# A change to a kernel

A Trainium2 kernel in Tile. Each change is traced through the code before it is run; then its result is given, and at the end why.

## The inputs

From the reference program:

~~~python
D_MODEL = 1024
BATCH = 1
SEQ = 256
DEPTH = 1
DEC_BATCH = 1
DEC_SEQ = 1024
PAST_LEN = 512
GRID_W = 64
D_BRANCH = 512
D_POOL = D_BRANCH
POOL_WINDOWS = (2, 4, 8, 16)
N_POOL_GROUPS = 4
POOL_GROUP = D_POOL // N_POOL_GROUPS
D_SGU = D_BRANCH
N_SGU_GROUPS = 4
SGU_GROUP = D_SGU // N_SGU_GROUPS
CHUNK = 128
D_MLSTM = D_BRANCH
N_MLSTM_HEADS = 4
HEAD_DIM = D_MLSTM // N_MLSTM_HEADS
MLSTM_CHUNK = 64
N_BRANCH = 3
D_FF = 4 * D_MODEL
EPS = 1e-6
IN_WIDTHS = (D_POOL, D_SGU, D_SGU, D_MLSTM, D_MLSTM, D_MLSTM, D_MLSTM, 4 * N_MLSTM_HEADS)
D_IN = D_POOL + 2 * D_SGU + 4 * D_MLSTM + 4 * N_MLSTM_HEADS + N_BRANCH * D_MODEL
kernel_name = "hybrid_pool_sgu_mlstm_diffusion_step"
_drawn_inputs = setup_inputs
def setup_inputs(seed: int = 0) -> dict:
    key = jax.random.key(seed)
    ks = jax.random.split(key, 25)
    f32 = jnp.float32
    H, Dh, D = N_MLSTM_HEADS, HEAD_DIM, D_MODEL
    def nrm(k, shape, s):
        return jax.random.normal(k, shape, f32) * s
    f_bias = 3.0 + 3.0 * jnp.linspace(0.0, 1.0, H, dtype=f32)
    b_i = nrm(ks[12], (DEPTH, 2 * H), 0.1)
    b_f = jnp.tile(f_bias, 2)[None, :] + nrm(ks[13], (DEPTH, 2 * H), 0.1)
    return {
        "x_prompt": nrm(ks[0], (BATCH, SEQ, D), 1.0),
        "x_sample": nrm(ks[1], (DEC_BATCH, DEC_SEQ, D), 1.0),
        "state_C": nrm(ks[2], (DEC_BATCH, DEPTH, 2, H, Dh, Dh), 0.1),
        "state_n": nrm(ks[3], (DEC_BATCH, DEPTH, 2, H, Dh), 0.1),
        "state_m": 1.0 + nrm(ks[4], (DEC_BATCH, DEPTH, 2, H), 0.5),
        "c": nrm(ks[5], (DEC_BATCH, D), 1.0),
        "c_ctx": nrm(ks[6], (D,), 1.0),
        "w_ada": nrm(ks[7], (DEPTH, D, 6 * D), 0.5 * D ** -0.5),
        "b_ada": nrm(ks[8], (DEPTH, 6 * D), 0.01),
        "g_norm1": 1.0 + nrm(ks[9], (DEPTH, D), 0.05),
        "g_norm2": 1.0 + nrm(ks[10], (DEPTH, D), 0.05),
        "w_in": nrm(ks[11], (DEPTH, D, D_IN), D ** -0.5),
        "b_gates": jnp.concatenate([b_i, b_f], axis=-1),
        "w_pool": nrm(ks[14], (DEPTH, N_POOL_GROUPS, POOL_GROUP, POOL_GROUP), POOL_GROUP ** -0.5),
        "pool_scale": 1.0 + nrm(ks[15], (DEPTH, D_POOL), 0.1),
        "g_sgu": 1.0 + nrm(ks[16], (DEPTH, D_SGU), 0.05),
        "w_sgu": nrm(ks[17], (DEPTH, N_SGU_GROUPS, CHUNK, CHUNK), CHUNK ** -0.5),
        "b_sgu": 1.0 + nrm(ks[18], (DEPTH, N_SGU_GROUPS, CHUNK), 0.1),
        "g_mlstm": 1.0 + nrm(ks[19], (DEPTH, D_MLSTM), 0.05),
        "w_branch": nrm(ks[20], (DEPTH, N_BRANCH, D_BRANCH, D), D_BRANCH ** -0.5),
        "w_out": nrm(ks[21], (DEPTH, D, D), D ** -0.5),
        "w_ff1": nrm(ks[22], (DEPTH, D, D_FF), D ** -0.5),
        "w_ff2": nrm(ks[23], (DEPTH, D_FF, D), D_FF ** -0.5),
        "g_final": 1.0 + nrm(ks[24], (D,), 0.05),
    }
def setup_inputs(seed=0):
    import zlib
    import numpy as np
    out = dict(_drawn_inputs(seed))
    spreads = {}
    factors = {'state_C': 5.62,
     'state_n': 8.0,
     'state_m': 8.0,
     'pool_scale': 3.369,
     'g_sgu': 5.996,
     'b_sgu': 3.218,
     'g_mlstm': 23.32,
     'g_norm2': 4.325}
    for name, (base, spread) in spreads.items():
        noise = np.random.default_rng([zlib.crc32(name.encode()), seed]).standard_normal(out[name].shape)
        drawn = base * np.exp(spread * noise) if base else spread * noise
        out[name] = __import__('jax').numpy.asarray(drawn.astype(out[name].dtype))
    for name, factor in factors.items():
        out[name] = (out[name] * factor).astype(out[name].dtype)
    return out
~~~

## The kernel

This version passes the check below. Parts that the changes do not touch are left out, as marked.

~~~python
from contextlib import ExitStack
import concourse.bass as bass
import concourse.tile as tile
from concourse import mybir
from concourse._compat import with_exitstack
F32 = mybir.dt.float32
F32R = mybir.dt.float32r
AF = mybir.ActivationFunctionType
ALU = mybir.AluOpType
PSUM = bass.MemoryType.PSUM
DRAM = bass.MemoryType.DRAM
P = 128
D = 1024
KT = D // P
NSAMP = 1024
T = 1280
NT = T // P
GROUPS = ((0, 512), (512, 512), (1024, 256))
H = 4
# ... lines 20 to 25 left out
NTMP, NRAW, NHL = 5, 2, 3
POOL_LO = (2, 5)
I_XP, I_SU, I_Q, I_K, I_V, I_O, I_BR = 0, 4, 8, 12, 16, 20, 24
C_COND, C_BA, C_G1, C_G2, C_PS, C_GS, C_GM, NCOLS = 0, 16, 32, 40, 48, 52, 56, 60
class Pinned:
    def __init__(self, tc, eng):
        self.tc, self.eng = tc, eng
    def __getattr__(self, op):
        def run(*args, **kw):
            return self.tc.keep_in_program_order(getattr(self.eng, op)(*args, **kw))
        return run
@with_exitstack
def hybrid_step(
    ctx: ExitStack,
    tc: tile.TileContext,
    xs, cols, consts, sel8, w_ada, b_ada, w_in, w_sv, w_gate, bg, m0, w_branch, w_out,
    w_ff1, w_ff2, w_pool, w_sgu, b_sgu, pcnt, state, gfin,
    y_out, st_out, m_out,
):
    nc = tc.nc
    engines = nc.vector, nc.scalar, nc.gpsimd, nc.tensor
    V, A, G, PE = engines
    SP = nc.sync
# ... lines 49 to 55 stand in the diff
    def slot(name, dt=F32R):
        return sp.tile([P, 512], dt, tag="s", name=name)
    def tmp(name, dt=F32):
        return tp.tile([P, 512], dt, tag="t", name=name)
    def ps_mm(name):
        return pp.tile([P, 512], F32, tag="mm", name=name, bufs=3)
    def ps_sd(name):
        return pp.tile([P, 512], F32, tag="sd", name=name, bufs=5)
    def small(shape, name, bufs=4):
        return cp.tile(shape, F32, tag=f"sm{shape[-1]}", name=name, bufs=bufs)
    def fetch_w(src, name):
        raw = wp.tile([P, 1024], F32, tag="raw", name=f"raw_{name}")
        SP.dma_start(raw, src)
        return raw
    def load_w(src, name, raw=None, eng=V):
        raw = fetch_w(src, name) if raw is None else raw
        hi = wp.tile([P, 1024], F32R, tag="hi", name=f"hi_{name}", bufs=NHL)
        lo = wp.tile([P, 1024], F32R, tag="lo", name=f"lo_{name}", bufs=NHL)
        A.copy(hi, raw)
        eng.tensor_tensor(lo, raw, hi.bitcast(F32), ALU.subtract)
        return hi, lo
    def split_pair(name):
        parts = []
        for g in (0, 1):
            hi, lo = slot(f"{name}h{g}"), slot(f"{name}l{g}")
# ... lines 81 to 84 left out
    def split_part(name, g):
        if g < 2:
            return slot(f"{name}h{g}"), slot(f"{name}l{g}")
        c = slot(f"{name}c")
        return c[:, 0:256], c[:, 256:512]
    def put_split(part, val):
        hi, lo = part
        V.tensor_copy(hi, val)
        V.tensor_tensor(lo, val, hi.bitcast(F32), ALU.subtract)
    def dense(ps, w, acts, g, ks=range(KT)):
        n = GROUPS[g][1]
        whi, wlo = w
        for k in ks:
            ahi, alo = acts[k][g]
            s = slice(k * P, (k + 1) * P)
            PE.matmul(ps[:, :n], whi[:, s], ahi, start=k == 0, stop=False)
            PE.matmul(ps[:, :n], whi[:, s], alo, start=False, stop=False)
            PE.matmul(ps[:, :n], wlo[:, s], ahi, start=False, stop=k == KT - 1)
    def rstd_of(ssq, n, name):
        r = small([P, 16], f"rs_{name}")
        V.tensor_scalar(r[:, :n], ssq, 1.0 / n_of[name[0]], EPS, ALU.mult, ALU.add)
# ... lines 106 to 109 left out
    shl = cp.tile([P, KT, 4], F32R, name="shl")
    z = cp.tile([P, 10 * D], F32, name="z")
    cp.tile([P, 24], F32, name="pad1")
    cst = cp.tile([P, 3 * P + 2], F32, name="cst")
    SP.dma_start(ccol, cols)
    SP.dma_start(cst, consts)
    ident = cst[:, 0:P]
    masks = (cst[:, P : 2 * P], cst[:, 2 * P : 3 * P])
    neghalf = cp.tile([P, 16], F32, name="neghalf")
    V.memset(neghalf, -0.5)
# ... lines 120 to 125 stand in the diff
    for i in range(4):
        SP.dma_start(xt[i], xs[i])
    def norm_rows(x, n, name):
        sq = small([P, 2], f"sq_{name}")
        for hf in (0, 1):
            junk = tmp(f"junk_{name}{hf}")
            A.activation(junk, x[:, hf * 512 : hf * 512 + 512], AF.Square, accum_out=sq[:, hf : hf + 1])
        s1 = small([P, 1], f"s1_{name}")
        V.tensor_tensor(s1, sq[:, 0:1], sq[:, 1:2], ALU.add)
        return rstd_of(s1, 1, name)
    def transpose_cols(src, g, k, name):
        ps = ps_sd(f"pt_{name}{g}_{k}")
        for i in range(GROUPS[g][1] // P):
            PE.transpose(ps[:, i * P : (i + 1) * P], src[i][:, k * P : (k + 1) * P], ident)
        return ps
    def modulate_cols(dst, ps, g, k, a, sh, name):
        n, j = GROUPS[g][1], 1 if g == 2 else 0
        val = tmp(f"val_{name}{g}_{k}")
        A.activation(val[:, :n], ps[:, :n], AF.Identity, bias=sh[:, k, j : j + 1], scale=a[:, k, j : j + 1])
        part = split_part(f"{name}{k}", g)
        put_split(part, val[:, :n])
# ... lines 147 to 162 left out
    scond = cp.tile([P, KT, 2], F32, name="scond")
# ... lines 164 to 173 left out
    uT = [[] for _ in range(KT)]
    mrows = [wp.tile([P, 1024], F32, tag=t, name=f"mrow_{t}", bufs=NHL) for t in ("hi", "lo")]
    pms, los = {}, []
    def mod_split(b, ks=range(KT), behind=2):
# ... lines 178 to 180 left out
        for k in ks:
# ... lines 182 to 186 left out
            while los and (k == KT - 1 or los[0][0] <= k - behind):
                k2, w2 = los.pop(0)
                PE.matmul(pm[0:4, :], sh0[:, k2, :], w2, start=False, stop=k2 == KT - 1)
    def mod_cols(b):
        half = b % 2
        kk = slice(half * 4, half * 4 + 4)
# ... lines 193 to 198 left out
        dst = sh1 if b < 2 else a1
# ... lines 200 to 202 left out
    V, A, G, PE = (Pinned(tc, e) for e in engines)
# ... lines 204 to 248 left out
    V, A, G, PE = engines
    wgh = wp.tile([P, KT, 100], F32R, tag="hi", name="wg_hi", bufs=NHL)
    wgl = wp.tile([P, KT, 100], F32R, tag="lo", name="wg_lo", bufs=NHL)
    for i in range(2):
        ks = slice(4 * i, 4 * i + 4)
# ... lines 254 to 257 left out
    for g in (1, 2):
        scale_rows(g)
        t0, n = GROUPS[g]
# ... lines 261 to 270 left out
    for g in range(3):
        t0, n = GROUPS[g]
        pg = ps_sd(f"pg{g}")
        for k in range(KT):
            ahi, alo = uT[k][g]
# ... lines 276 to 285 left out
    A.activation(z2, z2, AF.Exp, scale=-1.0)
# ... lines 287 to 299 left out
    for lo_, hi_, smp in ((0, NSAMP, True), (NSAMP, T, False)):
# ... lines 301 to 331 left out
    A.activation(z5, z3, AF.Exp, scale=-1.0)
# ... lines 333 to 335 left out
    for qi, src in enumerate((zi, z5, z4)):
        pc = ps_sd(f"pc{qi}")
# ... lines 338 to 343 left out
    dsel = tmp("dsel")[0:R36, 0:160].rearrange("p (q j c) -> p q j c", q=2, j=8)
    for qi, src in enumerate((dec, mprev)):
        V.tensor_tensor(
            dsel[:, qi], src.unsqueeze(1).to_broadcast([R36, 8, NT]),
            sel[0:36, :].unsqueeze(2).to_broadcast([R36, 8, NT]), ALU.mult)
    ones36 = tmp("ones36")[0:R36, 0:P]
    V.memset(ones36, 1.0)
    pd = ps_sd("pd")
# ... lines 352 to 356 left out
    for g in range(3):
        t0, n = GROUPS[g]
        r = slot(f"rhl{g}")
        V.memset(r.bitcast(F32), 0.0)
        V.tensor_copy(r[0:36, :n], z2[:, t0 : t0 + n])
        V.tensor_tensor(r[64:100, :n], z2[:, t0 : t0 + n], r[0:36, :n].bitcast(F32), ALU.subtract)
        rhl.append(r)
# ... lines 364 to 389 stand in the diff
            G.tensor_tensor(acc[j][0:1, :], acc[j][0:1, :], bt, ALU.add)
            G.dma_start(scr_mod[j : j + 1, b * 512 : (b + 1) * 512], acc[j][0:1, :])
    knat = z[:, 0:1280].rearrange("p (c t) -> p c t", t=P)
    vaug = z[:, 1280:2570].rearrange("p (c t) -> p c t", t=129)
    vs = z[:, 2570:5150].rearrange("p (c d t) -> p c d t", d=2, t=129)
    S = z[:, 5150:7730].rearrange("p (c d t) -> p c d t", d=2, t=129)
    so = z[:, 7730:9010]
    hn2 = [z[:, 9010 + i * 512 : 9522 + i * 512].rearrange("p (c t) -> p c t", t=P) for i in range(2)]
    def proj(idx, name, evict, eng=V):
        w, ps = begun.pop(name, (None, None))
        w = w or load_w(w_in[idx], name, eng=eng)
        for g in range(3):
            if ps is None or g > 0:
                ps = ps_mm(f"p_{name}{g}")
                dense(ps, w, uT, g)
            evict(g, ps)
    def head_proj(h):
        tiles = {}
        kq = slot(f"kq{h}", F32)
        for nm, idx, sc in (("k", I_K, float(P) ** -0.5), ("v", I_V, 1.0), ("q", I_Q, 1.0)):
            lst = tiles[nm] = []
# ... lines 411 to 420 left out
    def head(h, kT, vT, qT):
        for g in range(3):
            t0, n = GROUPS[g]
# ... lines 424 to 456 left out
        def ev_o(g, ps):
            t0, n = GROUPS[g]
            A.activation(so[:, t0 : t0 + n], ps[:, :n], AF.Sigmoid)
        ssq = small([P, 16], f"ssq{h}")
        for g in range(3):
            t0, n = GROUPS[g]
# ... lines 463 to 468 left out
            pw, qw = [], []
# ... lines 470 to 515 left out
            part = [tmp(f"yc{h}_{g}_{i}", F32R)[:, :n] for i in range(2)]
# ... lines 517 to 527 left out
    for q in range(2):
        wq = [load_w(w_sv[q, hf], f"sv{q}_{hf}", eng=G) for hf in range(2)]
        for i in range(NT):
# ... lines 531 to 534 left out
            for k in range(KT):
                whi, wlo = wq[k // 4]
# ... lines 537 to 544 left out
    V.reduce_sum(vs1, vsq, axis=mybir.AxisListType.X)
# ... lines 546 to 551 left out
    for gi, win in reversed(list(enumerate(POOL_WINDOWS))):
# ... lines 553 to 574 left out
        def winsum(src, dst, lo_, hi_, at, eng=V):
            w, left, right = 2, 1, 0
# ... lines 577 to 586 left out
            for a, b, l, r_ in reversed(need):
                eng.tensor_tensor(at(dst, a, b), at(src, a - l, b - l), at(src, a + r_, b + r_), ALU.add)
                src, dst = dst, src
            return src
        ca = winsum(A1, A2, 8, 72, lambda t, a, b: t[:, :, a:b], G)
        A.copy(B1[:, 8:24, :], ca[:, :, 8:72])
        rb_ = winsum(B1, B2, 8, 24, lambda t, a, b: t[:, a:b, :])
        V.tensor_tensor(
            rb_[:, 8:24, :], rb_[:, 8:24, :],
            pinv[:, 0:NSAMP].rearrange("p (r c) -> p r c", c=GRID_W), ALU.mult)
        ce = winsum(E1, E2, 8, 264, lambda t, a, b: t[:, a:b], G)
        G.tensor_tensor(ce[:, 8:264], ce[:, 8:264], pinv[:, NSAMP:], ALU.mult)
        for g in range(3):
            t0, n = GROUPS[g]
            if g < 2:
                src = rb_[:, 8 + g * 8 : 16 + g * 8, :].rearrange("p r c -> p (r c)")
            else:
                src = ce[:, 8:264]
            (G if g == 2 else V).tensor_tensor(xp[g][:, :n], src, xp[g][:, :n], ALU.subtract)
            ps = ps_sd(f"pp{gi}_{g}")
            PE.matmul(ps[:, :n], wpt[:, gi, :], xp[g][:, :n], start=True, stop=True)
            part = [tmp(f"ya{gi}_{g}_{i}", F32R)[:, :n] for i in range(2)]
            sc = ccol[:, C_PS + gi : C_PS + gi + 1]
            A.activation(part[0], ps[:, :n], AF.Copy, scale=sc)
# ... lines 611 to 621 stand in the diff
            t0, n = GROUPS[g]
            ncn = n // P
            ps = ps_sd(f"mx{ci}_{g}")
            for c in range(ncn):
                PE.matmul(
                    ps[:, c * P : (c + 1) * P], vn[t0 // P + c][:, ci * P : (ci + 1) * P], wst[:, ci, :],
                    start=True, stop=True)
            mt = tmp(f"mt{ci}_{g}")
            V.scalar_tensor_tensor(
# ... lines 631 to 680 stand in the diff
                    V.tensor_tensor(sg[:, :n], pb[:, :n], sg[:, :n], ALU.mult)
                    V.tensor_tensor(mg(d, g), mg(d, g), sg[:, :n], ALU.add)
    mT = [[] for _ in range(KT)]
    for g in range(3):
        for k in range(KT):
            part = split_part(f"m{k}", g)
            A.copy(part[0], mg(k, g))
            V.tensor_tensor(part[1], mg(k, g), part[0].bitcast(F32), ALU.subtract)
            mT[k].append(part)
    for i in range(NT):
        G.dma_start(xt[i], xs[i])
    def bcast_rows(off, name):
        tl = []
        for j in range(2):
            for hf in range(2):
                t = slot(f"{name}{j}{hf}", F32)
                G.dma_start(t, scr_mod[j : j + 1, off + hf * 512 : off + (hf + 1) * 512].partition_broadcast(P))
                tl.append(t)
        return tl
    gt1 = bcast_rows(0, "gt1")
    a2 = cp.tile([P, KT, 2], F32, name="a2")
    sh2 = cp.tile([P, KT, 2], F32, name="sh2")
    for j in range(2):
        G.dma_start(sh2[:, :, j], scr_mod[j, D : 2 * D].rearrange("(k p) -> p k", p=P))
        G.dma_start(a2[:, :, j], scr_mod[j, 2 * D : 3 * D].rearrange("(k p) -> p k", p=P))
    g2v = ccol[:, C_G2 : C_G2 + 8].unsqueeze(2).to_broadcast([P, 8, 2])
    V.scalar_tensor_tensor(a2, a2, 1.0, g2v, ALU.add, ALU.mult)
    raw2 = [[None] * KT for _ in range(2)]
# ... lines 709 to 715 stand in the diff
        V.reduce_sum(fs, fsq[:, tiles[0] : tiles[-1] + 1, :], axis=mybir.AxisListType.X)
        r = rstd_of(fs, len(tiles), f"f{g}")
        j = 1 if g == 2 else 0
        for qt in range(4):
# ... lines 720 to 726 stand in the diff
                    A.activation(v, xv, AF.Copy, scale=r[:, ii : ii + 1])
                else:
                    V.tensor_scalar(v, xv, r[:, ii : ii + 1], None, ALU.mult)
                xn.append(v)
            for kk in range(2):
                k = qt * 2 + kk
                ps = ps_sd(f"pt2{g}_{k}")
                for ii in range(n // P):
                    PE.transpose(ps[:, ii * P : (ii + 1) * P], xn[ii][:, kk * P : (kk + 1) * P], ident)
                if g == 2:
                    c = slot(f"u2{k}c")
                    u2c[k] = hi, lo = c[:, 0:256], c[:, 256:512]
                    A.activation(ps[:, :n], ps[:, :n], AF.Identity, bias=sh2[:, k, j : j + 1], scale=a2[:, k, j : j + 1])
                    V.tensor_copy(hi, ps[:, :n])
                    V.tensor_tensor(lo, ps[:, :n], hi.bitcast(F32), ALU.subtract)
                    continue
                rf = raw2[g][k] = slot(f"u2r{k}_{g}", F32)
                A.activation(rf, ps[:, :n], AF.Identity, bias=sh2[:, k, j : j + 1], scale=a2[:, k, j : j + 1])
                if g == 0 or k >= 4:
                    hi, lo = slot(f"u2h{k}_{g}"), slot(f"u2l{k}_{g}")
                    V.tensor_copy(hi, rf)
                    V.tensor_tensor(lo, rf, hi.bitcast(F32), ALU.subtract)
                    u2s[f"B{1 + k // 4}{1 + g}", k % 4] = hi, lo
# ... lines 750 to 762 stand in the diff
                    PE.matmul(ps[:, :256], mh[:, o : o + P], wlo[:, s], start=False, stop=k == KT - 1)
                gt = gt1[(2 if g == 2 else 0) + q // 2][:, (q % 2) * 256 : (q % 2) * 256 + 256]
                V.tensor_tensor(ps[:, :256], ps[:, :256], gt, ALU.mult)
                xq = xt[i][:, q * 256 : (q + 1) * 256]
                V.tensor_tensor(xq, xq, ps[:, :256], ALU.add)
# ... lines 768 to 899 stand in the diff
            A.dma_start(scr_h[fp][:, 0, :], a1)
            A.dma_start(scr_h[fp][:, 2, :], b1)
            A.dma_start(scr_h[fp][:, 3, :], b2)
            at = slice(fp % 4 * P, fp % 4 * P + P)
            A.dma_start(scr_c[0][fp // 4][:, :, at], self.hc.rearrange("p (q c) -> p q c", c=P))
            for s1, s2, s3, s4, x11, x12, x21, x22 in ((c1, c2, c3, c4, ca1, cb1, ca2, cb2), (x1, x2, a2_, x4, a1, b1, a2_, b2)):
                V.tensor_tensor(s1, x21, x22, ALU.add)
                V.tensor_tensor(s2, s1, x11, ALU.subtract)
                V.tensor_tensor(s3, x11, x21, ALU.subtract)
                V.tensor_tensor(s4, x12, s2, ALU.subtract)
            G.dma_start(scr_c[1][fp // 4][:, :, at], sc.rearrange("p (q c) -> p q c", c=P))
            for i, t in enumerate((x1, x2, a2_, x4)):
                G.dma_start(scr_s[fp][:, i, :], t)
    def second_sums(fp):
        q = [zs(16 + i) for i in range(4)]
        for r in range(2):
            SP.dma_start(zs(16 + 2 * r, 2), w_ff2[2 * fp + r])
        b11, b12, b21, b22 = q
        for out, x, y in ((b11, b12, b11), (b12, b22, b12), (b22, b22, b11), (b21, b22, b21)):
# ... lines 919 to 940 stand in the diff
    ctx.enter_context(pb)
    q2 = pb.enter_context(tc.tile_pool(name="q2", bufs=1, reuse_waits="tile"))
    p2 = pb.enter_context(tc.tile_pool(name="p2", bufs=8, space=PSUM, reuse_waits="tile"))
    gt2 = []
    for j in range(2):
        for hf in range(2):
            t = q2.tile([P, 512], F32, name=f"gt2{j}{hf}")
            G.dma_start(t, scr_mod[j : j + 1, 3 * D + hf * 512 : 3 * D + (hf + 1) * 512].partition_broadcast(P))
            gt2.append(t)
    gf = [q2.tile([P, 512], F32, name=f"gf{hf}") for hf in range(2)]
    for hf in range(2):
        G.dma_start(gf[hf], gfin[0:1, hf * 512 : hf * 512 + 512].partition_broadcast(P))
    R1, R2 = (0, 1, 2, 3, 8), (4, 5, 6, 7, 9)
    acc = {nm: [q2.tile([P, 512], F32, name=f"acc{nm}{j}") for j in range(5)] for nm in "UW"}
    PRODUCTS = {
        1: (scr_h, 0, 0, (0, 0)), 2: (scr_h, 2, 0, (1, 0)), 3: (scr_s, 3, 1, (1, 1)), 4: (scr_h, 3, 0, 2),
        5: (scr_s, 0, 1, 0), 6: (scr_s, 1, 1, 3), 7: (scr_s, 2, 1, 1),
    }
    FREE = (0, 2, 16, 18, 12, 14, 4, 6, 8, 10)
    def split2(raw, room):
        hi, lo = room("h"), room("l")
        A.copy(hi, raw)
        V.tensor_tensor(lo, raw, hi.bitcast(F32), ALU.subtract)
        return hi, lo
# ... lines 965 to 972 stand in the diff
                return (first4 if fp < 1 else six)(f"r{i}_{fp}{x}")
            return q2.tile([P, 512], F32R, tag=f"r{x}", name=f"r{i}_{fp}{x}", bufs=NFP)
        return split2(raw, room)
    def left(src, i, fp):
        raw = zs(FREE[fp] + 1) if n_ == 0 and fp < len(FREE) else first4(f"l{i}_{fp}r", F32)
        SP.dma_start(raw, src)
        def room(x):
            if n_ == 0 and fp < 3:
                return (first4, six, ring)[fp](f"l{i}_{fp}{x}")
            return (six if x == "h" else ring)(f"l{i}_{fp}{x}")
        return split2(raw, room)
    def left_context(part, at, i, j):
        raw = tmp2(f"c{i}_{j}r")
        SP.dma_start(raw, scr_c[part][j][:, at, :])
        return split2(raw, lambda x: q2.tile([P, 512], F32R, tag=f"c{x}", name=f"c{i}_{j}{x}", bufs=4))
    def gated_add(t, tok, hf):
        gt = gt2[(2 if tok >= 8 else 0) + hf]
        xs_ = xt[tok][:, hf * 512 : hf * 512 + 512]
        V.tensor_tensor(t, t, gt, ALU.mult)
# ... lines 992 to 1003 left out
        A.activation(x0, x0, AF.Copy, scale=r)
# ... lines 1005 to 1038 left out
    for n_, i in enumerate((1, 2, 6, 7, 4, 5, 3)):
        scr, at, part, cols_ = PRODUCTS[i]
# ... lines 1041 to 1052 left out
        for fp in range(NFP):
            src = scr_t[fp][:, cols_, :] if isinstance(cols_, int) else w_ff2[2 * fp + cols_[0], :, cols_[1] * 512 : cols_[1] * 512 + 512]
# ... lines 1055 to 1140 left out
def kernel(**inputs):
# ... lines 1142 to 1147 left out
    for name in _INS:
        arrays[f"in_{name}"] = a[name]
        args.append(nc.dram_tensor(f"in_{name}", a[name].shape, mybir.dt.from_np(a[name].dtype), kind="ExternalInput").ap())
    for shape, name in _OUTS:
        args.append(nc.dram_tensor(f"out_{name}", shape, F32, kind="ExternalOutput").ap())
# ... lines 1153 to 1161 left out
~~~

## The check

Each version is built for the chip and then run in the instruction-level simulator with its race detector on. The run must end, and the outputs must be finite and agree with the reference within bounds. A version can fail by a data race, a semaphore race, a deadlock, NaN or inf, wrong values, a read of memory that it has not written, or a refusal by the build. The simulator fills memory that was never written with NaN and refuses most reads of bytes that still belong to an earlier tile. Tile gives a tile its slot at its first write; tiles of one tag take their slots in the order in which the code first writes them, while other ready work may be reordered; a deadlock over slots is found when the kernel is built.

## Change 1, to the kernel above

~~~diff
--- before.py
+++ after.py
@@ -49,7 +49,7 @@
     cp = ctx.enter_context(tc.tile_pool(name="cp", bufs=1))
     dp = ctx.enter_context(tc.tile_pool(name="dp", bufs=1, space=DRAM))
     pa, pw = ExitStack(), ExitStack()
-    sp = pa.enter_context(tc.tile_pool(name="sp", bufs=60))
+    sp = pa.enter_context(tc.tile_pool(name="sp", bufs=58))
     wp = pw.enter_context(tc.tile_pool(name="wp", bufs=NRAW))
     tp = pw.enter_context(tc.tile_pool(name="tp", bufs=NTMP))
     pp = pa.enter_context(tc.tile_pool(name="pp", bufs=3, space=PSUM))
@@ -120,6 +120,7 @@
     a1 = cp.tile([P, KT, 2], F32, name="a1")
     sh1 = cp.tile([P, KT, 2], F32, name="sh1")
     scr_ya = dp.tile([2, H, P, T], F32, name="scr_ya")
+    scr_yb = dp.tile([2, H, P, T], F32, name="scr_yb")
     scr_yc = dp.tile([2, H, P, T], F32, name="scr_yc")
     scr_mod = dp.tile([2, 4 * D], F32, name="scr_mod")
     xt = [z[:, i * D : (i + 1) * D] for i in range(NT)]
@@ -364,26 +365,20 @@
     selr = cp.tile([100, 8], F32R, name="selr")
     V.tensor_copy(selr, sel)
     macc = []
-    def mod_piece(i):
-        b, kk = i // 4, i % 4
-        if kk == 0:
-            macc[:] = [tmp(f"acc{b}_{j}") for j in range(2)]
+    def mod_piece(i, raw):
+        b, k = i // 8, i % 8
+        if k == 0:
+            macc[:] = [tmp2(f"acc{b}_{j}") for j in range(2)]
         acc = macc
-        wa = wp.tile([P, 2, 512], F32, tag="raw", name=f"wb{b}_{kk}")
-        SP.dma_start(
-            wa, w_ada[kk * 2 * P : (kk + 1) * 2 * P, 2048 + b * 512 : 2048 + (b + 1) * 512]
-            .rearrange("(k p) c -> p k c", p=P))
-        for k2 in range(2):
-            k = kk * 2 + k2
-            for j in range(2):
-                if k == 0:
-                    V.tensor_scalar(acc[j], wa[:, k2, :], scond[:, k, j : j + 1], None, ALU.mult)
-                else:
-                    V.scalar_tensor_tensor(
-                        acc[j], wa[:, k2, :], scond[:, k, j : j + 1], acc[j], ALU.mult, ALU.add)
-        if kk < 3:
+        SP.dma_start(raw, w_ada[k * P : (k + 1) * P, 2048 + b * 512 : 2048 + (b + 1) * 512])
+        for j in range(2):
+            if k == 0:
+                V.tensor_scalar(acc[j], raw, scond[:, k, j : j + 1], None, ALU.mult)
+            else:
+                V.scalar_tensor_tensor(acc[j], raw, scond[:, k, j : j + 1], acc[j], ALU.mult, ALU.add)
+        if k < 7:
             return
-        bt = tmp(f"bt{b}")[0:1, :]
+        bt = tmp2(f"bt{b}")[0:1, :]
         G.dma_start(bt, b_ada[0:1, 2048 + b * 512 : 2048 + (b + 1) * 512])
         for j in range(2):
             G.partition_all_reduce(acc[j], acc[j], P, bass.bass_isa.ReduceOp.add)
@@ -611,11 +606,33 @@
             V.scalar_tensor_tensor(part[1], ps[:, :n], sc, part[0].bitcast(F32), ALU.mult, ALU.subtract)
             for i in range(2):
                 A.dma_start(scr_ya[i, gi, :, t0 : t0 + n], part[i].bitcast(F32))
+    def zs(i, n=1):
+        return z[:, i * 512 : (i + n) * 512]
+    SUMS = {"T1": "B11", "T3": "B12", "T2": "B22", "T4": "B21"}
+    def quarter_sums(raw):
+        for kk in range(4):
+            b11, b21, b12, b22 = raw["B11"][kk], raw["B21"][kk], raw["B12"][kk], raw["B22"][kk]
+            if raw is u_raw:
+                for t, k, g in ((b11, kk, 0), (b12, kk, 1), (b22, kk + 4, 1), (b21, kk + 4, 0)):
+                    hi, lo = uT[k][g]
+                    V.tensor_tensor(t, hi.bitcast(F32), lo.bitcast(F32), ALU.add)
+            for out, x, y in ((b11, b12, b11), (b12, b22, b12), (b22, b22, b11), (b21, b22, b21)):
+                V.tensor_tensor(out, x, y, ALU.subtract)
+    def split_sum(dst, raw, nm):
+        for kk in range(4):
+            t = raw[SUMS[nm]][kk]
+            if nm == "T2" and kk < 3:
+                hi, lo = (six(f"t2{i}{kk}") for i in "hl")
+            else:
+                hi, lo = slot(f"{nm}h{kk}"), slot(f"{nm}l{kk}")
+            A.copy(hi, t)
+            V.tensor_tensor(lo, t, hi.bitcast(F32), ALU.subtract)
+            dst[nm, kk] = hi, lo
+    u_raw = {nm: [zs(i + kk) for kk in range(4)] for nm, i in (("B21", 0), ("B22", 4), ("B12", 8), ("B11", 12))}
     wst = z[:, 9216:9728].rearrange("p (g c) -> p g c", c=P)
     bst = z[:, 9728:10240].rearrange("p (g c) -> p g c", c=P)
     SP.dma_start(wst, w_sgu)
     SP.dma_start(bst, b_sgu.partition_broadcast(P))
-    ys = []
     for ci in range(4):
         mix = []
         for g in range(3):
@@ -631,50 +648,184 @@
                 chunks(mt[:, :n]), chunks(ps[:, :n]), ccol[:, C_GS + ci : C_GS + ci + 1],
                 bst[:, ci, :].unsqueeze(1).to_broadcast([P, ncn, P]), ALU.mult, ALU.add)
             mix.append(mt)
-        parts = []
         def ev_su(g, ps):
-            n = GROUPS[g][1]
+            t0, n = GROUPS[g]
             V.tensor_tensor(mix[g][:, :n], mix[g][:, :n], ps[:, :n], ALU.mult)
             part = split_part(f"yb{ci}", g)
             put_split(part, mix[g][:, :n])
-            parts.append(part)
+            for i in range(2):
+                A.dma_start(scr_yb[i, ci, :, t0 : t0 + n], part[i].bitcast(F32))
         proj(I_SU + ci, f"su{ci}", ev_su)
-        ys.append(parts)
+        if ci == 0:
+            quarter_sums(u_raw)
+    pw.close()
+    edge = ctx.enter_context(tc.tile_pool(name="edge", bufs=1, side="right"))
+    edge.tile([P, 120], F32, name="pad2")
+    q1 = ctx.enter_context(tc.tile_pool(name="q1", bufs=1, side="right", reuse_waits="tile"))
+    def first4(name, dt=F32R):
+        return q1.tile([P, 512], dt, tag="e", name=name, bufs=4)
+    def six(name):
+        return q1.tile([P, 512], F32R, tag="th", name=name, bufs=6)
+    def ring(name, dt=F32R):
+        return q1.tile([P, 512], dt, tag="w", name=name, bufs=7)
+    def tmp2(name, dt=F32):
+        return q1.tile([P, 512], dt, tag="s", name=name, bufs=6)
+    def split(raw, name, room=ring):
+        hi, lo = room(f"{name}h"), room(f"{name}l")
+        A.copy(hi, raw)
+        V.tensor_tensor(lo, raw, hi.bitcast(F32), ALU.subtract)
+        return hi, lo
+    def load_half(src, name):
+        raw = first4(f"raw_{name}", F32)
+        SP.dma_start(raw, src)
+        hi, lo = six(f"hi_{name}"), ring(f"lo_{name}")
+        A.copy(hi, raw)
+        V.tensor_tensor(lo, raw, hi.bitcast(F32), ALU.subtract)
+        return hi, lo
+    def product(ps, w, right, ks=range(4), first=True, end=True):
+        whi, wlo = w
+        for k in ks:
+            s = slice(k % 4 * P, k % 4 * P + P)
+            ahi, alo = right(k)
+            PE.matmul(ps, whi[:, s], ahi, start=first and k == ks[0], stop=False)
+            PE.matmul(ps, whi[:, s], alo, start=False, stop=False)
+            PE.matmul(ps, wlo[:, s], ahi, start=False, stop=end and k == ks[-1])
+    class Pair:
+        def __init__(self, name, n, weights, raw, quad, right, context, eng):
+            self.name, self.n, self.right_, self.uc, self.eng = name, n, right, context, eng
+            self.a1, self.a2, self.b1, self.b2 = (zs(quad + i) for i in range(4))
+            self.rooms = {0: (first4,) * 4, 1: (ring, ring, ring, first4)}.get(n, (first4, first4, ring, ring))
+            self.raw = []
+            for f in range(2):
+                r = zs(raw + 2 * f, 2)
+                SP.dma_start(r, weights[f])
+                self.raw += [r[:, 0:512], r[:, 512:1024]]
+        def prod(self, w, nm):
+            ps = ps_sd(f"f{nm}_{self.name}")
+            product(ps, w, lambda k: self.right_[nm, k])
+            return ps
+        def context(self, f, w, half, first):
+            o = self.pc[:, f * 256 : f * 256 + 256]
+            product(o, w, lambda k: self.uc[k], range(half * 4, half * 4 + 4), first=first, end=not first)
+            if not first:
+                self.context_done(self.hc[:, f * 256 : f * 256 + 256], o)
+        def begin(self):
+            a11, a12, a21, a22 = self.raw
+            self.w11 = split(a11, f"a11_{self.name}", self.rooms[0])
+            ps = self.prod(self.w11, "B11")
+            A.copy(self.a1, ps)
+            A.copy(self.a2, ps)
+            self.w12 = split(a12, f"a12_{self.name}", self.rooms[1])
+            ps = self.prod(self.w12, "B21")
+            V.tensor_tensor(self.a1, self.a1, ps, ALU.add)
+            self.done(self.a1)
+        def contexts(self):
+            a11, a12, a21, a22 = self.raw
+            self.pc = ps_mm(f"fc{self.name}")
+            self.hc = tmp2(f"hc{self.name}")
+            self.context(0, self.w11, 0, True)
+            self.context(0, self.w12, 1, False)
+            self.context(1, split(a21, f"a21_{self.name}", self.rooms[2]), 0, True)
+            self.w22 = split(a22, f"a22_{self.name}", self.rooms[3])
+            self.context(1, self.w22, 1, False)
+        def rest(self):
+            a11, a12, a21, a22 = self.raw
+            for out, x, y, op in (
+                (a22, a21, a22, ALU.add), (a21, a11, a21, ALU.subtract), (a11, a22, a11, ALU.subtract),
+                (a12, a12, a11, ALU.subtract),
+            ):
+                self.eng.tensor_tensor(out, x, y, op)
+            ps = self.prod(self.w22, "T4")
+            A.copy(self.b2, ps)
+            ps = self.prod(split(a11, f"s2_{self.name}"), "T2")
+            V.tensor_tensor(self.a2, self.a2, ps, ALU.add)
+            ps = self.prod(split(a21, f"s3_{self.name}"), "T3")
+            V.tensor_tensor(self.b1, self.a2, ps, ALU.add)
+            ps = self.prod(split(a22, f"s1_{self.name}"), "T1")
+            V.tensor_tensor(self.a2, self.a2, ps, ALU.add)
+            V.tensor_tensor(self.b2, self.b1, self.b2, ALU.subtract)
+            V.tensor_tensor(self.b1, self.b1, ps, ALU.add)
+            self.done(self.b2)
+            self.done(self.b1)
+            self.b1, self.b2 = self.b2, self.b1
+            ps = self.prod(split(a12, f"s4_{self.name}"), "B22")
+            V.tensor_tensor(self.a2, self.a2, ps, ALU.add)
+            self.done(self.a2)
+    ORDER = (1, 0, 2)
+    scr_g = [[dp.tile([P, T], F32, name=f"scr_g{r}_{d}") for d in range(KT)] for r in range(3)]
+    class GatePair(Pair):
+        def done(self, t):
+            A.activation(t, t, AF.Sigmoid)
+        def context_done(self, t, ps):
+            A.activation(t, ps, AF.Sigmoid)
+        def store(self, r, d):
+            for f, (t1, t2) in enumerate(((self.a1, self.a2), (self.b1, self.b2))):
+                dst = scr_g[r][d + f]
+                A.dma_start(dst[:, 0:512], t1)
+                A.dma_start(dst[:, 512:1024], t2)
+                A.dma_start(dst[:, 1024:1280], self.hc[:, f * 256 : f * 256 + 256])
+    us = {}
+    for kk in range(4):
+        us["B11", kk], us["B21", kk], us["B22", kk] = uT[kk][0], uT[kk + 4][0], uT[kk + 4][1]
+    NGP = 3 * KT // 2
+    gates = {}
+    def gate_pair(n):
+        r, d = ORDER[n // 4], n % 4 * 2
+        i = I_BR + r * KT + d
+        odd = n % 2
+        gates[n] = GatePair(
+            f"g{n}", n, (w_in[i], w_in[i + 1]), 8 if odd else 16, 4 if odd else 0, us, [uT[k][2] for k in range(KT)], G)
+    split_sum(us, u_raw, "T4")
+    split_sum(us, u_raw, "T3")
+    for n in (0, 1):
+        gate_pair(n)
+        gates[n].begin()
+    split_sum(us, u_raw, "T2")
+    split_sum(us, u_raw, "T1")
+    for n in (0, 1):
+        gates[n].contexts()
+    piece = 0
+    for n in range(NGP):
+        if n not in gates:
+            gate_pair(n)
+            gates[n].begin()
+            gates[n].contexts()
+        gates[n].rest()
+        gates[n].store(ORDER[n // 4], n % 4 * 2)
+        del gates[n]
+        while n > 0 and piece < 64 and piece < 6 * n:
+            mod_piece(piece, zs(12 + piece % 4))
+            piece += 1
     zoff = (0, 4096, 8192)
     def mg(d, g):
         n = GROUPS[g][1]
         return z[:, zoff[g] + d * n : zoff[g] + (d + 1) * n]
-    for ri, r in enumerate((1, 0, 2)):
-        if ri > 0:
-            scr = scr_ya if r == 0 else scr_yc
-            ys = [[] for _ in range(4)]
+    for ri, r in enumerate(ORDER):
+        scr = (scr_ya, scr_yb, scr_yc)[r]
+        ys = [[] for _ in range(4)]
+        for g in range(3):
+            for kc in range(4):
+                t0, n = GROUPS[g]
+                part = split_part(f"y{r}_{kc}", g)
+                for i in range(2):
+                    SP.dma_start(part[i].bitcast(F32), scr[i, kc, :, t0 : t0 + n])
+                ys[kc].append(part)
+        for d in range(KT):
+            if d % 2 == 0:
+                wb = [load_half(w_branch[r, d // 2][:, i * 512 : i * 512 + 512], f"wb{r}_{d}_{i}") for i in range(2)]
             for g in range(3):
-                for kc in range(4):
-                    t0, n = GROUPS[g]
-                    part = split_part(f"y{r}_{kc}", g)
-                    for i in range(2):
-                        SP.dma_start(part[i].bitcast(F32), scr[i, kc, :, t0 : t0 + n])
-                    ys[kc].append(part)
-        for d in range(KT):
-            w = load_w(w_in[I_BR + r * KT + d], f"br{r}_{d}")
-            if d % 2 == 0:
-                wb = load_w(w_branch[r, d // 2], f"wb{r}_{d}")
-            for g in range(3):
-                n = GROUPS[g][1]
-                ps = ps_mm(f"br{r}_{d}_{g}")
-                dense(ps, w, uT, g)
-                sg = tmp(f"sg{r}_{d}_{g}")
-                A.activation(sg[:, :n], ps[:, :n], AF.Sigmoid)
+                t0, n = GROUPS[g]
+                sg = slot(f"sg{r}_{d}_{g}", F32)
+                SP.dma_start(sg[:, :n], scr_g[r][d][:, t0 : t0 + n])
                 pb = ps_sd(f"pb{r}_{d}_{g}")
                 for kc in range(4):
                     yh, yl = ys[kc][g]
-                    s = slice(kc * 256 + (d % 2) * P, kc * 256 + (d % 2) * P + P)
-                    PE.matmul(pb[:, :n], wb[0][:, s], yh, start=kc == 0, stop=False)
-                    PE.matmul(pb[:, :n], wb[0][:, s], yl, start=False, stop=False)
-                    PE.matmul(pb[:, :n], wb[1][:, s], yh, start=False, stop=kc == 3)
-                unit = (ri * KT + d) * 3 + g
-                if unit < 64 and unit % 8 < 4:
-                    mod_piece(unit // 8 * 4 + unit % 8)
+                    whi, wlo = wb[kc // 2]
+                    o = kc % 2 * 256 + (d % 2) * P
+                    s = slice(o, o + P)
+                    PE.matmul(pb[:, :n], whi[:, s], yh, start=kc == 0, stop=False)
+                    PE.matmul(pb[:, :n], whi[:, s], yl, start=False, stop=False)
+                    PE.matmul(pb[:, :n], wlo[:, s], yh, start=False, stop=kc == 3)
                 if ri == 0:
                     V.tensor_tensor(mg(d, g), pb[:, :n], sg[:, :n], ALU.mult)
                 else:
@@ -709,7 +860,7 @@
     u2s, u2c = {}, [None] * KT
     scr_x = [dp.tile([P, D], F32, name=f"scr_x{i}") for i in range(NT)]
     fsq = cp.tile([P, NT, 4], F32, name="fsq")
-    def modulate_ff(g, room=tmp):
+    def modulate_ff(g):
         t0, n = GROUPS[g]
         tiles = range(t0 // P, (t0 + n) // P)
         fs = small([P, 4], f"fs{g}")[:, : len(tiles)]
@@ -720,7 +871,7 @@
             xn = []
             for ii, i in enumerate(tiles):
                 if ii % 2 == 0:
-                    t = room(f"xn{i}_{qt}")
+                    t = tmp2(f"xn{i}_{qt}")
                 v = t[:, (ii % 2) * 256 : (ii % 2) * 256 + 256]
                 xv = xt[i][:, qt * 256 : (qt + 1) * 256]
                 if ii % 2 == 0:
@@ -750,13 +901,13 @@
     def project_out(g):
         t0, n = GROUPS[g]
         for q in range(4):
-            wq = [load_w(w_out[q, hf], f"wo{g}{q}_{hf}") for hf in range(2)]
+            wq = [load_half(w_out[q, i // 2][:, i % 2 * 512 : i % 2 * 512 + 512], f"wo{g}{q}_{i}") for i in range(4)]
             for i in range(t0 // P, (t0 + n) // P):
                 o = i * P - t0
                 ps = ps_mm(f"po{q}_{i}")
                 for k in range(KT):
-                    whi, wlo = wq[k // 4]
-                    s = slice((k % 4) * 256, (k % 4 + 1) * 256)
+                    whi, wlo = wq[k // 2]
+                    s = slice((k % 2) * 256, (k % 2 + 1) * 256)
                     mh, ml = mT[k][g]
                     PE.matmul(ps[:, :256], mh[:, o : o + P], whi[:, s], start=k == 0, stop=False)
                     PE.matmul(ps[:, :256], ml[:, o : o + P], whi[:, s], start=False, stop=False)
@@ -768,132 +919,29 @@
                 A.activation(ps[:, 256:512], xq, AF.Square, accum_out=fsq[:, i, q : q + 1])
                 if q == 3:
                     SP.dma_start(scr_x[i], xt[i])
-    ROWS_OF = {"T1": (0, 0), "T3": (1, 0), "T2": (1, 4), "T4": (0, 4)}
-    def row_sums():
-        for kk in range(4):
-            b11, b21, b12, b22 = raw2[0][kk], raw2[0][kk + 4], raw2[1][kk], raw2[1][kk + 4]
-            for out, x, y in ((b11, b12, b11), (b12, b22, b12), (b22, b22, b11), (b21, b22, b21)):
-                V.tensor_tensor(out, x, y, ALU.subtract)
-    def split_sum(nm):
-        g, o = ROWS_OF[nm]
-        for kk in range(4):
-            if nm == "T2" and kk < 3:
-                hi, lo = (six(f"t2{i}{kk}") for i in "hl")
-            else:
-                hi, lo = slot(f"{nm}h{kk}"), slot(f"{nm}l{kk}")
-            A.copy(hi, raw2[g][kk + o])
-            V.tensor_tensor(lo, raw2[g][kk + o], hi.bitcast(F32), ALU.subtract)
-            u2s[nm, kk] = hi, lo
     project_out(0)
     modulate_ff(0)
     project_out(1)
     modulate_ff(1)
-    row_sums()
-    split_sum("T4")
+    quarters = (("B11", 0, 0), ("B21", 0, 4), ("B12", 1, 0), ("B22", 1, 4))
+    raw2q = {nm: raw2[g][o : o + 4] for nm, g, o in quarters}
+    quarter_sums(raw2q)
+    split_sum(u2s, raw2q, "T4")
     project_out(2)
-    pw.close()
-    edge = ctx.enter_context(tc.tile_pool(name="edge", bufs=1, side="right"))
-    edge.tile([P, 120], F32, name="pad2")
-    q1 = ctx.enter_context(tc.tile_pool(name="q1", bufs=1, side="right", reuse_waits="tile"))
     NFP = NFF // 2
     scr_h = [dp.tile([P, 4, 512], F32, name=f"scr_h{fp}") for fp in range(NFP)]
     scr_c = [[dp.tile([P, 4, 512], F32, name=f"scr_c{i}{j}") for j in range(NFP // 4)] for i in range(2)]
     scr_s = [dp.tile([P, 4, 512], F32, name=f"scr_s{fp}") for fp in range(NFP)]
     scr_t = [dp.tile([P, 4, 512], F32, name=f"scr_t{fp}") for fp in range(NFP)]
-    def first4(name, dt=F32R):
-        return q1.tile([P, 512], dt, tag="e", name=name, bufs=4)
-    def six(name):
-        return q1.tile([P, 512], F32R, tag="th", name=name, bufs=6)
-    def ring(name, dt=F32R):
-        return q1.tile([P, 512], dt, tag="w", name=name, bufs=5)
-    def tmp2(name, dt=F32):
-        return q1.tile([P, 512], dt, tag="s", name=name, bufs=6)
-    def zs(i, n=1):
-        return z[:, i * 512 : (i + n) * 512]
-    def split(raw, name, room=ring):
-        hi, lo = room(f"{name}h"), room(f"{name}l")
-        A.copy(hi, raw)
-        V.tensor_tensor(lo, raw, hi.bitcast(F32), ALU.subtract)
-        return hi, lo
-    def product(ps, w, right, ks=range(4), first=True, end=True):
-        whi, wlo = w
-        for k in ks:
-            s = slice(k % 4 * P, k % 4 * P + P)
-            ahi, alo = right(k)
-            PE.matmul(ps, whi[:, s], ahi, start=first and k == ks[0], stop=False)
-            PE.matmul(ps, whi[:, s], alo, start=False, stop=False)
-            PE.matmul(ps, wlo[:, s], ahi, start=False, stop=end and k == ks[-1])
-    class Pair:
-        def __init__(self, fp):
-            self.fp = fp
-            self.a1, self.a2, self.b1, self.b2 = (zs((8 if fp % 2 else 12) + i) for i in range(4))
-            self.rooms = {0: (first4,) * 4, 1: (ring, ring, ring, first4)}.get(fp, (first4, first4, ring, ring))
-            self.raw = []
-            for f in range(2):
-                r = zs(4 * (fp % 2) + 2 * f, 2)
-                SP.dma_start(r, w_ff1[2 * fp + f])
-                self.raw += [r[:, 0:512], r[:, 512:1024]]
-        def prod(self, w, nm):
-            ps = ps_sd(f"f{nm}_{self.fp}")
-            product(ps, w, lambda k: u2s[nm, k])
-            return ps
-        def squared_relu(self, t):
+    class FeedPair(Pair):
+        def done(self, t):
             A.activation(t, t, AF.Relu)
             A.activation(t, t, AF.Square)
-        def context(self, f, w, half, first):
-            o = self.pc[:, f * 256 : f * 256 + 256]
-            product(o, w, lambda k: u2c[k], range(half * 4, half * 4 + 4), first=first, end=not first)
-            if not first:
-                t = self.hc[:, f * 256 : f * 256 + 256]
-                A.activation(t, o, AF.Relu)
-                A.activation(t, t, AF.Square)
-        def begin(self):
-            a11, a12, a21, a22 = self.raw
-            fp = self.fp
-            self.w11 = split(a11, f"a11_{fp}", self.rooms[0])
-            ps = self.prod(self.w11, "B11")
-            A.copy(self.a1, ps)
-            A.copy(self.a2, ps)
-            self.w12 = split(a12, f"a12_{fp}", self.rooms[1])
-            ps = self.prod(self.w12, "B21")
-            V.tensor_tensor(self.a1, self.a1, ps, ALU.add)
-            self.squared_relu(self.a1)
-        def contexts(self):
-            a11, a12, a21, a22 = self.raw
-            fp = self.fp
-            self.pc = ps_mm(f"fc{fp}")
-            self.hc = tmp2(f"hc{fp}")
-            self.context(0, self.w11, 0, True)
-            self.context(0, self.w12, 1, False)
-            self.context(1, split(a21, f"a21_{fp}", self.rooms[2]), 0, True)
-            self.w22 = split(a22, f"a22_{fp}", self.rooms[3])
-            self.context(1, self.w22, 1, False)
-        def rest(self):
-            fp = self.fp
-            a11, a12, a21, a22 = self.raw
-            for out, x, y, op in (
-                (a22, a21, a22, ALU.add), (a21, a11, a21, ALU.subtract), (a11, a22, a11, ALU.subtract),
-                (a12, a12, a11, ALU.subtract),
-            ):
-                V.tensor_tensor(out, x, y, op)
-            ps = self.prod(self.w22, "T4")
-            A.copy(self.b2, ps)
-            ps = self.prod(split(a11, f"s2_{fp}"), "T2")
-            V.tensor_tensor(self.a2, self.a2, ps, ALU.add)
-            ps = self.prod(split(a21, f"s3_{fp}"), "T3")
-            V.tensor_tensor(self.b1, self.a2, ps, ALU.add)
-            ps = self.prod(split(a22, f"s1_{fp}"), "T1")
-            V.tensor_tensor(self.a2, self.a2, ps, ALU.add)
-            V.tensor_tensor(self.b2, self.b1, self.b2, ALU.subtract)
-            V.tensor_tensor(self.b1, self.b1, ps, ALU.add)
-            self.squared_relu(self.b2)
-            self.squared_relu(self.b1)
-            self.b1, self.b2 = self.b2, self.b1
-            ps = self.prod(split(a12, f"s4_{fp}"), "B22")
-            V.tensor_tensor(self.a2, self.a2, ps, ALU.add)
-            self.squared_relu(self.a2)
+        def context_done(self, t, ps):
+            A.activation(t, ps, AF.Relu)
+            A.activation(t, t, AF.Square)
         def sums(self):
-            fp, a1, a2_, b1, b2 = self.fp, self.a1, self.a2, self.b1, self.b2
+            fp, a1, a2_, b1, b2 = self.n, self.a1, self.a2, self.b1, self.b2
             ca1, ca2, cb1, cb2 = (self.hc[:, i * P : (i + 1) * P] for i in range(4))
             x1, x2, x4, sc = (tmp2(f"x{i}_{fp}") for i in (1, 2, 4, "c"))
             c1, c2, c3, c4 = (sc[:, i * P : (i + 1) * P] for i in range(4))
@@ -919,22 +967,26 @@
             G.tensor_tensor(out, x, y, ALU.subtract)
         G.dma_start(scr_t[fp], zs(16, 4).rearrange("p (q c) -> p q c", c=512))
     pairs = {}
+    def feed_pair(fp):
+        odd = fp % 2
+        pairs[fp] = FeedPair(
+            f"{fp}", fp, (w_ff1[2 * fp], w_ff1[2 * fp + 1]), 4 if odd else 0, 8 if odd else 12, u2s, u2c, V)
     for fp in (0, 1):
-        pairs[fp] = Pair(fp)
+        feed_pair(fp)
         pairs[fp].begin()
-    modulate_ff(2, tmp2)
+    modulate_ff(2)
     for nm in ("T3", "T2", "T1"):
-        split_sum(nm)
+        split_sum(u2s, raw2q, nm)
     for fp in (0, 1):
         pairs[fp].contexts()
     for fp in range(NFP):
-        pr = pairs.pop(fp, None)
-        if pr is None:
-            pr = Pair(fp)
-            pr.begin()
-            pr.contexts()
-        pr.rest()
-        pr.sums()
+        if fp not in pairs:
+            feed_pair(fp)
+            pairs[fp].begin()
+            pairs[fp].contexts()
+        pairs[fp].rest()
+        pairs[fp].sums()
+        del pairs[fp]
         second_sums(fp)
     pa.close()
     pb = ExitStack()
@@ -965,8 +1017,10 @@
     def right(src, i, fp):
         if n_ == 0 and fp < len(FREE):
             raw = zs(FREE[fp])
+        elif fp % 2:
+            raw = tmp2(f"r{i}_{fp}r")
         else:
-            raw = q2.tile([P, 512], F32, tag="raw", name=f"r{i}_{fp}r", bufs=4)
+            raw = q2.tile([P, 512], F32, tag="raw", name=f"r{i}_{fp}r", bufs=2)
         SP.dma_start(raw, src)
         def room(x):
             if n_ == 0 and fp < 3:
~~~

### Trace

1. The diff, hunk by hunk.
   - `sp` goes from 60 to 58 buffers of tag "s", 2 KiB each per partition.
   - `scr_yb`, a DRAM tile, is added.
   - `mod_piece` takes one 512-column raw per k, for 64 pieces, with scratch from `tmp2`.
   - `zs`, `SUMS`, `quarter_sums`, `split_sum` and `u_raw` (z slots 0 to 15) are added. `ys` for the SGU branch now goes through `scr_yb`.
   - `pw.close()`, `q1` and the class `Pair` move ahead of the gates. `ring` goes from 5 to 7. `GatePair`, `scr_g` and the 12 gate pairs are new.
   - The branch loop reads gates from `scr_g` and weights through `load_half`.
   - `modulate_ff` uses `tmp2` and `project_out` uses `load_half`.
   - `FeedPair` replaces the old `Pair`, and `split_sum` gets new arguments.
   - In `right`, odd fp takes `tmp2`, and tag "raw" goes from 4 to 2 buffers.

2. Space. `sp` loses 2 × 2048 = 4096 bytes. `q1` holds 4 + 6 + 7 + 6 = 23 tiles against 21, a gain of 4096 bytes. With `sp` and `q1` live together the total equals the old one. In the last phase `q2` loses two tiles of tag "raw", 4096 bytes, which offsets the larger `q1`. Space closes.

3. Names. `mod_piece` calls `tmp2`, defined later, but its first call is inside the gate loop, after the definition. `zs` is defined before `u_raw`. `scr_yb` is written by `A.dma_start(scr_yb[i, ci, :, t0 : t0 + n], ...)` for all ci and g before the loop over `ORDER` reads it. `mod_piece` runs `while n > 0 and piece < 64 and piece < 6 * n`: 6 pieces after n=1, 36 after n=6, and 64 after n=11 (the bound 66 is cut to 64). All eight b are covered.

4. Operands. `quarter_sums` runs on V with F32 z tiles, F32 slots or bitcast slots. The pair's `eng` is G for gates, whose four subtractions and sums touch only z, which is SBUF. The Trainium skill's PSUM page bars GpSimd from PSUM; no new G operand is there. The `ps` operands go to V and A. This closes.

5. Gate phase, sp slots. Do they fit in 58? uT holds per k two pairs and one shared tile: 8 × 5 = 40. `us` keeps `uT[kk][0]`, `uT[kk + 4][0]` and `uT[kk + 4][1]`, and the context uses g=2. `uT[kk][1]` for kk < 4 is last read by `proj(I_SU + 3, ...)`, so 8 slots come back and 32 remain. T4 and T3 take 16, giving 48. T2 takes two (kk=3 only, the rest go to `six`), giving 50, and T1 takes 8, giving 58. The raws lie in z, so nothing extra is held. It fits exactly.

6. Gate phase, z slots. Which are live when `begin` writes? The signature is `(name, n, weights, raw, quad, ...)` and the call passes `8 if odd else 16, 4 if odd else 0`. Pair 0 has raw 16 to 19 and quad 0 to 3; pair 1 has raw 8 to 11 and quad 4 to 7. T4 sits in B21, slots 0 to 3, and T3 in B12, slots 8 to 11; both are split before the pairs. T2 sits in `SUMS["T2"] = "B22"`, slots 4 to 7, and `split_sum(us, u_raw, "T2")` comes after `gates[1].begin()`.
   Pair 1's `begin` does `A.copy(self.a1, ps)` into z slot 4 and `A.copy(self.a2, ps)` into slot 5. The T2 split then reads `zs(4)` and `zs(5)`, which hold a sigmoid and a partial product. Tile orders these accesses, so there is no race, but T2 for kk=0 and 1 is wrong for all 12 pairs. The values are finite and the gates are wrong. This is a finding of kind F, if the build is reached.

7. Where `vn` lies, against `quarter_sums` at `ci == 0`, is in lines left out; nothing is concluded from it.

8. q1 rings in the gate phase. Pair 0 takes `first4` for a11 and a12, four tiles; in `contexts` a21 waits for w11, freed by `self.context(0, self.w11, 0, True)`, issued earlier. Pair 1 takes four `ring` tiles of 7 in `begin`. `six` holds T2's six tiles until the last gate pair; `load_half` takes `six` only afterwards. `tmp2` holds two `acc`, up to two `hc` (pairs 0 and 1) and a passing `bt`, out of 6. No cycle appears.

9. Feed phase, sp slots, where the pool now has 58. Before `project_out(0)`: mT 40 and `gt1` 4, giving 44. `project_out(0)` frees mT of g=0, 16 slots, giving 28. `modulate_ff(0)` adds 8 raws and 16 split tiles, giving 52. `project_out(1)` frees 16 of mT and the two `gt1` tiles of j=0, giving 34. `modulate_ff(1)` adds 8 raws and 8 split tiles (only k >= 4), giving 50.

10. `split_sum(u2s, raw2q, "T4")`: each kk takes two slots and then frees its raw, whose last reader is the subtract into `lo`. The count goes 50 to 54, with a peak of 55. `project_out(2)` frees mT of g=2 (8) and the last two `gt1`, giving 44. This is 12 raws, 24 B tiles and 8 T4 tiles: 44, which agrees.

11. `modulate_ff(2)` adds eight `u2{k}c` slots, giving 52. T3: 52 to 56, with a peak of 57. T2: kk=0..2 go to `six` and free three raws, giving 53; kk=3 takes two (55) and frees one (54). T1: kk=0 56 then 55; kk=1 57 then 56; kk=2 58 then 57. At kk=3 `hi` takes the 58th slot and `lo` needs a 59th.

12. Can any of the 58 be freed before `lo` is written? They are: B11, B21, B22 24; `u2c` 8; T4 8; T3 8; T2 2; T1 kk=0..2 6; raw kk=3 1; `hi` kk=3 1. The sum is 58. The B, T and `u2c` tiles are read by `prod` and `context` of every pair up to fp = NFP − 1, the last of them after this split; in particular `feed_pair(2)` and later still read B11. The raw is an operand of `V.tensor_tensor(lo, t, hi.bitcast(F32), ALU.subtract)`, and `hi` too, so neither goes before `lo` has a slot.

13. Could first-write order help? Tiles of one tag are first written in code order, so `lo` follows `hi`, and no later tile matters. Other ready work may be reordered, but later pairs need T1 at kk=3 in `product(ps, w, lambda k: self.right_[nm, k])` for "T1", so their releases lie behind `lo`. With 60 buffers the peak of 59 fitted; with 58 it does not. The wait is circular.

14. Remaining places. In `right`, odd fp takes `tmp2` (6) and even fp "raw" (2); each raw is freed once `split2` has run, so two suffice for progress. `FeedPair` passes raw 0 or 4 and quad 12 or 8, matching the old arithmetic.

15. Two faults stand. The overwritten T2 of the gates would give wrong values, but only in a run. The missing 59th slot of `sp` at T1, kk=3, holds on every schedule and is met when slots are handed out at build. The forecast is a deadlock over slots of tag "s", found when the kernel is built.

Verdict before the run: it deadlocks (chance of passing: 3 in 100).

### Result

The version deadlocked.

~~~text
DeadlockException: Deadlock detected!
Tile T1l3_11752 (needed by I-11754, InstTensorTensor from kernel.py::629) is waiting for a slot of tag 's' of pool 'sp' (bufs=58); all of that tag's slots are held by T1h0_11739, T1h1_11743, T1h2_11747, T1h3_11751, T1l0_11740, T1l1_11744, T1l2_11748, T2h3_11735, T2l3_11736, T3h0_11707, T3h1_11711, T3h2_11715, T3h3_11719, T3l0_11708, T3l1_11712, T3l2_11716, T3l3_11720, T4h0_11158, T4h1_11162, T4h2_11166, T4h3_11170, T4l0_11159, T4l1_11163, T4l2_11167, T4l3_11171, u20c_11645, u21c_11652, u22c_11662, u23c_11669, u24c_11679, u25c_11686, u26c_11696, u27c_11703, u2h0_0_10394, u2h1_0_10405, u2h2_0_10 [cut]
Tile a22_2l_12217 (needed by I-12219, InstTensorTensor from kernel.py::676) is waiting for a slot of tag 'w' of pool 'q1' (bufs=7); all of that tag's slots are held by a21_2h_12200, a21_2l_12201, a22_2h_12216, s1_0h_11933, s1_0l_11934, s1_1h_12059, s1_1l_12060.
Tile fB21_2_12156 (needed by I-12157, InstMatmult from kernel.py::690) is waiting for a slot of tag 'sd' of pool 'pp' (bufs=5); all of that tag's slots are held by fB11_2_12137, fB22_0_11961, fB22_1_12087, fT1_0_11937, fT1_1_12063.
Tile a12_3h_12381 (needed by I-12383, InstTensorCopy from kernel.py::675) is waiting for a slot of tag 'e' of pool 'q1' (bufs=4); all of that tag's slots are held by a11_3h_12362, a11_3l_12363, a12_2h_12152, a12_2l_12153.
If the tiles on a line above must be live at the same time, raise bufs= for their tag or give some of them another tag.
  line 1207, in kernel: with tile.TileContext(nc, schedule_with_timeline_sim=True) as tc:
~~~

## Trying a fix

Steps 11 to 13 found it: T1l3 needs the 59th slot of sp, bufs=58. Moving one buffer from ring supplies it. Step 6's T2 needs its split before gates[1].begin(). If vn lies in z, quarter_sums must wait until ci == 3.

~~~diff
--- before.py
+++ after.py
@@ -50,5 +50,5 @@
     dp = ctx.enter_context(tc.tile_pool(name="dp", bufs=1, space=DRAM))
     pa, pw = ExitStack(), ExitStack()
-    sp = pa.enter_context(tc.tile_pool(name="sp", bufs=58))
+    sp = pa.enter_context(tc.tile_pool(name="sp", bufs=59))
     wp = pw.enter_context(tc.tile_pool(name="wp", bufs=NRAW))
     tp = pw.enter_context(tc.tile_pool(name="tp", bufs=NTMP))
@@ -657,5 +657,5 @@
                 A.dma_start(scr_yb[i, ci, :, t0 : t0 + n], part[i].bitcast(F32))
         proj(I_SU + ci, f"su{ci}", ev_su)
-        if ci == 0:
+        if ci == 3:
             quarter_sums(u_raw)
     pw.close()
@@ -668,5 +668,5 @@
         return q1.tile([P, 512], F32R, tag="th", name=name, bufs=6)
     def ring(name, dt=F32R):
-        return q1.tile([P, 512], dt, tag="w", name=name, bufs=7)
+        return q1.tile([P, 512], dt, tag="w", name=name, bufs=6)
     def tmp2(name, dt=F32):
         return q1.tile([P, 512], dt, tag="s", name=name, bufs=6)
@@ -778,8 +778,8 @@
     split_sum(us, u_raw, "T4")
     split_sum(us, u_raw, "T3")
+    split_sum(us, u_raw, "T2")
     for n in (0, 1):
         gate_pair(n)
         gates[n].begin()
-    split_sum(us, u_raw, "T2")
     split_sum(us, u_raw, "T1")
     for n in (0, 1):
~~~

The peak of 59 now fits. Bytes of sp plus q1 stay equal: one buffer more, one fewer. Ring at 6 exceeds the 5 of the passing kernel, and project_out needs four per q. T2 reads z slots 4 to 7 before pair 1 writes them, and vn is read before u_raw is written. The main risk is the last phase, never reached so far, where tmp2 now also serves odd fp in right, beside left-out users. Chance of passing: 77 in 100.

The patched version passed the check.

The run confirms that 59 slots of `sp` and 6 of `ring` suffice and that the outputs agree with the reference; it was not run on a chip. The patch cures the shortage and gives up one buffer of `ring`. Splitting T2 before `gate_pair(0)` orders more than step 6 needs. "`quarter_sums` must wait until ci == 3" guesses at left-out lines: no run tested that hunk alone.

## Why change 1 failed

The rule: a tile that is still read keeps its slot, so a tag needs as many buffers as its largest set of live tiles. It comes from the message and from the count in steps 9 to 12. The earlier kernel reached the same 59 at this point, and its `bufs=60` covered it.

The second fault has its own rule: Tile orders conflicting accesses to z in the order of the code, but it does not keep a value that the code overwrites before its last reader. A raw sum in z therefore has to be split before a pair takes its slots. The raw sums of the feed-forward lie in `sp` tiles, before the change and after it, and the pairs' writes to z cannot reach them.

On a chip. The build stops while the instructions are being ordered, so no program exists and nothing reaches a chip.

The trace in hindsight. The real cause was reached. Steps 9 to 12 decided it, and they hold on recounting.

Step 7 left open where `vn` lies, which left-out lines decide. The patched version moves `quarter_sums` to `ci == 3`.

Step 6 named a second fault, the T2 split after pair 1's `begin`. The code supports it, but the build stopped first, so no run showed its wrong values. The patched version lacks it, because it splits T2 before either pair begins.

To carry over. When a change trims the `bufs` of a shared tag, count its live tiles at the peak of every phase that uses the tag, including the moment when a split holds its source, `hi` and `lo` together, and not only in the phase being rewritten.
